# A change to a kernel

A Trainium2 kernel in raw Bass. Each change is traced through the code before it is run; then its result is given, and at the end why.

## The inputs

From the reference program:

~~~python
D_MODEL = 1024
BATCH = 1
SEQ = 256
DEPTH = 2
ATTN_HEAD_DIM = 64
ATTN_HEADS = D_MODEL // (2 * ATTN_HEAD_DIM)
ATTN_WIDTH = ATTN_HEADS * 2 * ATTN_HEAD_DIM
Q_BLOCK = 128
NUM_BUCKETS = 32
MAX_EXACT = NUM_BUCKETS // 2
MAX_DISTANCE = 128
SSD_D_INNER = 2 * D_MODEL
SSD_HEAD_DIM = 64
SSD_HEADS = SSD_D_INNER // SSD_HEAD_DIM
SSD_GROUPS = 4
SSD_D_STATE = 128
SSD_CONV = 4
SSD_CHUNK = 128
SSD_CONV_DIM = SSD_D_INNER + 2 * SSD_GROUPS * SSD_D_STATE
SSD_IN_DIM = 2 * SSD_D_INNER + 2 * SSD_GROUPS * SSD_D_STATE + SSD_HEADS
FFN_DIM = D_MODEL * 7 // 2
N_EXPERTS = 8
TOP_K = 2
NORM_EPS = 1e-6
kernel_name = "hybrid_diffattn_ssd_moe"
_drawn_inputs = setup_inputs
def setup_inputs(seed: int = 0) -> dict:
    key = jax.random.key(seed)
    ks = iter(jax.random.split(key, 40))
    n_even = (DEPTH + 1) // 2
    n_odd = DEPTH // 2
    def nrm(shape, scale):
        return jax.random.normal(next(ks), shape, jnp.float32) * scale
    def gain(shape):
        return 1.0 + nrm(shape, 0.02)
    dt0 = jnp.exp(jax.random.uniform(next(ks), (n_odd, SSD_HEADS), jnp.float32)
                  * (math.log(0.1) - math.log(0.001)) + math.log(0.001))
    dt_bias = dt0 + jnp.log(-jnp.expm1(-dt0))
    a_log = jnp.log(jax.random.uniform(next(ks), (n_odd, SSD_HEADS), jnp.float32, minval=1.0, maxval=16.0))
    return {
        "x": nrm((BATCH, SEQ, D_MODEL), 1.0),
        "rel_bias": nrm((NUM_BUCKETS, ATTN_HEADS), 0.5),
        "norm_mix": gain((DEPTH, D_MODEL)),
        "norm_ffn": gain((DEPTH, D_MODEL)),
        "attn_w_in": nrm((n_even, D_MODEL, 3 * ATTN_WIDTH), D_MODEL ** -0.5),
        "attn_q_gain": gain((n_even, ATTN_HEAD_DIM)),
        "attn_k_gain": gain((n_even, ATTN_HEAD_DIM)),
        "attn_lambda": nrm((n_even, 4, ATTN_HEAD_DIM), 0.1),
        "attn_subln": gain((n_even, 2 * ATTN_HEAD_DIM)),
        "attn_w_out": nrm((n_even, ATTN_WIDTH, D_MODEL), ATTN_WIDTH ** -0.5),
        "ffn_w_gate": nrm((n_even, D_MODEL, FFN_DIM), D_MODEL ** -0.5),
        "ffn_w_up": nrm((n_even, D_MODEL, FFN_DIM), D_MODEL ** -0.5),
        "ffn_w_down": nrm((n_even, FFN_DIM, D_MODEL), FFN_DIM ** -0.5),
        "ssd_w_in": nrm((n_odd, D_MODEL, SSD_IN_DIM), D_MODEL ** -0.5),
        "ssd_conv_w": nrm((n_odd, SSD_CONV, SSD_CONV_DIM), SSD_CONV ** -0.5),
        "ssd_conv_b": nrm((n_odd, SSD_CONV_DIM), 0.02),
        "ssd_dt_bias": dt_bias,
        "ssd_a_log": a_log,
        "ssd_d": gain((n_odd, SSD_HEADS)),
        "ssd_norm": gain((n_odd, SSD_D_INNER)),
        "ssd_w_out": nrm((n_odd, SSD_D_INNER, D_MODEL), SSD_D_INNER ** -0.5),
        "moe_router": nrm((n_odd, D_MODEL, N_EXPERTS), D_MODEL ** -0.5),
        "moe_w_gate": nrm((n_odd, N_EXPERTS, D_MODEL, FFN_DIM), D_MODEL ** -0.5),
        "moe_w_up": nrm((n_odd, N_EXPERTS, D_MODEL, FFN_DIM), D_MODEL ** -0.5),
        "moe_w_down": nrm((n_odd, N_EXPERTS, FFN_DIM, D_MODEL), FFN_DIM ** -0.5),
    }
def setup_inputs(seed=0):
    import zlib
    import numpy as np
    out = dict(_drawn_inputs(seed))
    spreads = {}
    factors = {}
    for name, (base, spread) in spreads.items():
        noise = np.random.default_rng([zlib.crc32(name.encode()), seed]).standard_normal(out[name].shape)
        drawn = base * np.exp(spread * noise) if base else spread * noise
        out[name] = __import__('jax').numpy.asarray(drawn.astype(out[name].dtype))
    for name, factor in factors.items():
        out[name] = (out[name] * factor).astype(out[name].dtype)
    return out
~~~

## The kernel

This version passes the check below. Parts that the changes do not touch are left out, as marked.

~~~python
import math
from contextlib import ExitStack
import numpy as np
import concourse.bass as bass
from concourse import mybir
F32 = mybir.dt.float32
F32R = mybir.dt.float32r
I32 = mybir.dt.int32
ALU = mybir.AluOpType
ACT = mybir.ActivationFunctionType
AX_X = mybir.AxisListType.X
P = 128
D = 1024
KD = D // P
T = 256
TT = T // P
# ... lines 17 to 25 left out
E = 8
SLOTS = 96
PASSES = 3
JOBS = E * PASSES
# ... lines 30 to 46 left out
NORM_MIX, NORM_FFN, CONV_B, SSD_NORM, SUBLN, Q_GAIN, K_GAIN = 0, 16, 32, 56, 72, 73, 74
# ... lines 48 to 84 left out
class Chain:
    def __init__(self, eng, sem):
        self.eng, self.sem, self.n = eng, sem, 0
    def link(self, ins):
        self.n += 1
        ins.then_inc(self.sem, 1)
        self.eng.wait_ge(self.sem, self.n)
class Banks:
    def __init__(self, full, free, tile_end):
        self.full, self.free, self.tile_end = full, free, tile_end
        self.count, self.fulls = [0] * 8, [0] * 8
        self.at = {}
    def plan(self, name, bank, tile=None):
        self.at[name] = (bank, self.count[bank], self.fulls[bank], tile)
        self.count[bank] += 1
        self.fulls[bank] += tile is None
    def claim(self, pe, name):
        b, k = self.at[name][:2]
        if k:
            pe.wait_ge(self.free[b], k)
# ... lines 105 to 113 left out
    def release(self, ins, name):
        ins.then_inc(self.free[self.at[name][0]], 1)
    def released(self, eng, name):
        b, k = self.at[name][:2]
        eng.wait_ge(self.free[b], k + 1)
# ... lines 119 to 150 left out
        tiles += [("gate", c), ("up", c)]
        if c:
            tiles.append(("down", c - 1))
    tiles.append(("down", NC_F - 1))
    return tiles
def hybrid_trunk(nc, x, rel_bias, norm_mix, norm_ffn, attn_w_in, attn_q_gain, attn_k_gain, attn_lambda,
# ... lines 157 to 161 left out
    ND = len(DT)
    ET = expert_tiles()
    EXPERT = {name: m for m, name in enumerate(ET)}
    NE = len(ET)
    assert NE % RING == 0
    with ExitStack() as ctx:
        def sb(name, shape, dt=F32):
            return ctx.enter_context(nc.sbuf_tensor(name, shape, dt))
        def sem(name):
            return ctx.enter_context(nc.semaphore(name))
        cst = sb("cst", [P, NCONST])
        colA = sb("colA", [P, 96])
        colB = sb("colB", [P, 80])
        rows = sb("rows", [P, 2, P])
        dcol = sb("dcol", [P, 16])
        small = sb("small", [P, 64])
# ... lines 178 to 180 left out
        tables = sb("tables", [P, 768])
# ... lines 182 to 190 left out
        hTg = act_parts(2048, 2, KD, SLOTS)
# ... lines 192 to 201 left out
        def carve(spec, region, at, end):
            got = []
            for shape in spec:
                n = int(np.prod(shape))
                v = region[:, at:at + n]
                if len(shape) > 1:
                    names = " ".join("abc"[:len(shape)])
                    v = v.rearrange(f"p ({names}) -> p {names}", **{"abc"[i]: s for i, s in enumerate(shape)})
                got.append(v)
                at += n
            assert at <= end, (at, end)
            return got
# ... lines 214 to 217 left out
        hid, sg = carve([(2, 4 * T), (4, 512)], *LAYER)
        hid = hid.rearrange("p b (f t) -> p b f t", f=4)
        (xsT, BT, CT, xd, xw, Bn, cbm, stS, dec, eC, cvb, wdt, dtv, dta, da, acs, w0, alog, rg) = carve(
            [(16, T), (4, T), (4, T), (2, 2 * 512), (2, 512), (2, P), (2, 2 * P), (2, 512), (4, 512), (2, 512),
             (2, 512), (KD, SH), (TT, SH), (TT, SH), (TT, SH), (TT, SH), (SH,), (2, SH), (2, T)], *LAYER)
# ... lines 223 to 225 left out
        hankel = slot_mem(3)[:, TT * D:SLOT].rearrange("p (h t) -> p h t", h=HEADS)
        AT = slot_mem(3)[:, 0:HEADS * 384].rearrange("p (h n) -> p h n", h=HEADS)
        onehot, ubias = tables[0:BUCKETS + 1, 0:NDIST], tables[0:HEADS, 384:384 + NDIST]
        scratch = nc.dram_tensor("bias_by_distance", (HEADS, 512), F32).ap()
        h_rows = nc.dram_tensor("h_rows", (T, D), F32).ap()
# ... lines 231 to 238 stand in the diff
        squared = small[:, 46:48]
        dense_in_slot = [sum(1 for n in range(1, ND) if DENSE_SLOT[n % DENSE_RING] == s) for s in range(RING)]
        def weights_landed(eng, n, q):
            slot = DENSE_SLOT[n % DENSE_RING]
            if n == 0:
# ... lines 244 to 246 left out
        def expert_landed(eng, tile, job):
            m = EXPERT[tile]
# ... lines 249 to 254 left out
        def C(name, n=P):
            a, b = CONSTS[name]
            return cst[0:n, a:b]
        bank = [ctx.enter_context(nc.psum_tensor(f"bank{b}", [P, 512], F32)) for b in range(8)]
        full = [sem(f"full{b}") for b in range(8)]
        free = [sem(f"free{b}") for b in range(8)]
        w_hi, w_lo = sem("w_hi"), sem("w_lo")
        w_used = sem("w_used")
        def dense_tile_end(eng, tile):
            eng.wait_ge(w_used, 4 * DENSE[tile] + 4)
# ... lines 265 to 273 left out
        for at in range(28):
# ... lines 275 to 324 left out
        XNAT_BANK = {0: 5, 2: 6, 1: 7, 3: 0}
# ... lines 326 to 341 left out
        WQ = 4 * ND
        EXPERT_BUFFER = [(WQ + i) % SPLITS for i in range(SPLITS)]
        def tile_finished(eng, tile, job):
            eng.wait_ge(w_used, job * 4 * NE + (WQ + 4 * EXPERT[tile] + 4))
# ... lines 346 to 349 left out
        def job_claim(eng, name, job):
            b, k = J.at[name][:2]
            eng.wait_ge(free[b], job * USES[b] + (BASE[b] + k))
        def job_released(eng, name, job):
            b, k = J.at[name][:2]
            eng.wait_ge(free[b], job * USES[b] + (BASE[b] + k + 1))
# ... lines 356 to 374 left out
        router_ready, in_gain_row, rows_ready = sem("router_ready"), sem("in_gain_row"), sem("rows_ready")
        token_rate, rate_ready = sem("token_rate"), sem("rate_ready")
# ... lines 377 to 386 left out
            "xw_ready", "arg1_ready", "dec_ready", "m_ready", "ce_ready"))
        cbm_ready = sem("cbm_ready")
        z_silu, gated, y_sq, y_rstd, y_ready = (sem(n) for n in ("z_silu", "gated", "y_sq", "y_rstd", "y_ready"))
        top_diff, top_exp, sel_ready, flag_ready = (sem(n) for n in ("top_diff", "top_exp", "sel_ready", "flag_ready"))
        place_ready = sem("place_ready")
# ... lines 392 to 398 stand in the diff
        table_ready = sem("table_ready")
        def cols(w, c0):
            return w[:, c0:c0 + 512].rearrange("(k p) n -> p k n", p=P)
        def rws(w, t):
            return w[512 * t:512 * (t + 1), :].rearrange("(k p) n -> p k n", p=P)
# ... lines 404 to 429 left out
        def _(sp):
# ... lines 431 to 444 left out
            sp.dma_start(small[0:SH, 16:17], ssd_d[0].rearrange("(n a) -> n a", a=1)).then_inc(in_misc, 16)
            sp.dma_start(relb[0:BUCKETS, :], rel_bias).then_inc(in_misc, 16)
            sp.dma_start(onehot[:, :], hot).then_inc(in_misc, 16)
            sp.dma_start(lam_in, attn_lambda.rearrange("o a d -> o (a d)").broadcast_to([P, 4 * HD])).then_inc(in_lam, 16)
# ... lines 449 to 455 left out
            def job_tiles(e, job, first):
                for m, (kind, c) in enumerate(ET):
                    slot = EXPERT_SLOT[m % RING]
                    if not first or m >= RING:
                        sp.wait_ge(w_lo, job * 4 * NE + (WQ + 4 * (m - RING + 1)))
# ... lines 461 to 477 left out
        def _(pool):
# ... lines 479 to 486 left out
            pool.dma_start(alog[:, 0, :], ssd_a_log[0:1, :].broadcast_to([P, SH])).then_inc(in_dt, 16)
            pool.dma_start(alog[:, 1, :], ssd_dt_bias[0:1, :].broadcast_to([P, SH])).then_inc(in_dt, 16)
            pool.dma_start(router[:, :, :], moe_router[0].rearrange("(k p) n -> p k n", p=P)).then_inc(in_router, 16)
# ... lines 490 to 504 left out
            for g in range(GROUPS):
# ... lines 506 to 508 left out
                nc.gpsimd.tensor_tensor(xw[:, g % 2, :].rearrange("p (h d) -> p h d", d=HD),
                                        xd[:, g % 2, 0:512].rearrange("p (h d) -> p h d", d=HD),
                                        w0[:, g * HPG:(g + 1) * HPG].unsqueeze(2).broadcast_to([P, HPG, HD]),
                                        ALU.mult).then_inc(xw_ready, 1)
                for half in range(2):
                    B.released(pool, ("ab", g, half, 1))
                    nc.gpsimd.tensor_tensor(eC[:, half, :].rearrange("p (h l) -> p h l", l=P),
                                            eC[:, half, :].rearrange("p (h l) -> p h l", l=P),
                                            CT[:, g, P:T].unsqueeze(1).broadcast_to([P, 4, P]),
                                            ALU.mult).then_inc(ce_ready, 1)
            for i in XNAT_BANK:
                B.released(pool, ("xnat", i))
# ... lines 521 to 533 stand in the diff
            pool.wait_ge(summed, 16)
            def add_rows(job):
                pool.wait_ge(y_ready_e, 2 * (job + 2))
                if job:
                    pool.wait_ge(summed, 16 * (job + 1))
                pool.indirect_dma_start(out[0], bass.IndirectOffsetOnAxis(this_token, 0), ynat[0:SLOTS, :], None,
                                        compute_op=ALU.add).then_inc(summed, 16)
            def fetch_rows(job):
# ... lines 542 to 544 left out
                pool.indirect_dma_start(hrow[0:SLOTS, :], None, h_rows, bass.IndirectOffsetOnAxis(next_token, 0))\
# ... lines 546 to 554 left out
            with pool.If(more > 0):
                jobs(E, JOBS)
                add_rows(JOBS - 1)
                pool.wait_ge(summed, 16 * (JOBS + 1))
                pool.wait_ge(in_hrow, 16 * JOBS)
            with pool.Else():
                add_rows(E - 1)
                pool.wait_ge(summed, 16 * (E + 1))
                pool.wait_ge(in_hrow, 16 * E)
        @block.tensor
        def _(pe):
# ... lines 566 to 598 left out
            def keep_busy(b, products, width=512, moving=cst):
                for _ in range(products):
                    mm(bank[b][:, 0:width], C("ident"), moving[:, 0:width], True, True)
            def project(tile, banks, q, fresh=None):
# ... lines 603 to 615 left out
                last.then_inc(w_used, 1)
            def down(acc, tile, first, last_tile, between=None):
# ... lines 618 to 625 left out
                for q in range(4):
# ... lines 627 to 642 left out
                    last.then_inc(w_used, 1)
# ... lines 644 to 702 left out
            for t in range(6):
                tile = DT[t]
                for q in range(4):
# ... lines 706 to 711 left out
                    else:
# ... lines 713 to 721 left out
                        last.then_inc(w_used, 1)
# ... lines 723 to 835 left out
            for b in range(4):
                B.released(pe, ("ssd_acc", b))
                for k in (2 * b, 2 * b + 1):
                    for tt in range(TT):
                        last = mm(bank[4][:, tt * P:(tt + 1) * P], xT[:, k, tt * P:(tt + 1) * P],
                                  router[:, k, :].unsqueeze(1).broadcast_to([P, P // E, E]),
                                  k == 0 and tt == 0, k == KD - 1 and tt == TT - 1, True)
            B.finish(last, "logits")
            for i in XNAT_BANK:
                B.claim(pe, ("xnat", i))
                for k in range(4):
# ... lines 847 to 853 stand in the diff
            mm(bank[2][:, 0:2 * E], C("before"), sel[:, 0:2 * E], True, False)
            mm(bank[2][:, E:2 * E], C("ones"), sel[:, 0:E], False, True)
            mm(bank[2][:, 2 * E:3 * E], C("ones"), sel[:, 0:E], True, False)
            B.finish(mm(bank[2][:, 2 * E:3 * E], C("ones"), sel[:, E:2 * E], False, True), "rank")
            keep_busy(3, 2, T)
            def gather_first():
                pe.wait_ge(place_ready, 1)
                for half in range(2):
                    b = 1 + 2 * half
                    for tt in range(TT):
                        B.released(pe, ("xnat", 2 * tt + half))
# ... lines 865 to 888 left out
            def job_body(job, first=False):
                def split_products(tile, act, o, first, last_one, between=None):
                    m = EXPERT[tile]
                    for q in range(4):
                        if between:
                            between(q)
                        pe.wait_ge(w_lo, job * 4 * NE + (WQ + 4 * m + q + 1))
# ... lines 896 to 901 left out
                        last.then_inc(w_used, 1)
# ... lines 903 to 908 left out
                def down_chunk(c, between=None):
# ... lines 910 to 912 left out
                    split_products(("down", c), lambda q, j, part: ehidT[:, c % 2, part, q, :],
                                   lambda j: bank[4 + j][0:SLOTS, :],
                                   lambda q, j: c == 0 and q == 0, lambda q, j: c == NC_F - 1 and q == 3, between)
                def turn_hidden(c):
                    job_claim(pe, ("hidT", c), job)
                    pe.wait_ge(hid_ready, job * NC_F + (c + 1))
                    for j in range(4):
                        last = nc.tensor.transpose(bank[6][:, j * SLOTS:(j + 1) * SLOTS], ehid[0:SLOTS, j * P:(j + 1) * P],
                                                   cst[0:SLOTS, 0:SLOTS])
                    last.then_inc(full[6], 1)
                def half_gathered(q):
                    if q % 2 == 0:
                        pe.wait_ge(free[1 + q], job * USES[1 + q] + BASE[1 + q])
# ... lines 926 to 932 stand in the diff
                    if c:
                        turn_hidden(c - 1)
                    projected("up", c, 2 + c % 2, list_inside if first and c == 0 else None)
                    if c == 2:
                        job_claim(pe, "list", job)
# ... lines 938 to 959 left out
        def _(act):
            chain = Chain(act, act_step)
            fn = nc.scalar.activation
# ... lines 963 to 975 left out
            def squares(n):
                for b in range(4):
                    B.released(act, (SUMMED[n], b))
                    fn(sqT[:, 2 * b:2 * b + 2, :], xT[:, 2 * b:2 * b + 2, :], ACT.Square).then_inc(sq_ready, 1)
            def token_rms(n, width):
# ... lines 981 to 985 left out
                fn(rstd[:, 0:width], rstd[:, 0:width], ACT.Exp, scale=-0.5).then_inc(rstd_ready, 1)
            def split(n, q):
# ... lines 988 to 992 left out
                if i >= SPLITS:
                    act.wait_ge(w_used, i - SPLITS + 1)
# ... lines 995 to 1001 left out
            def copy_v(t):
                for tt in range(TT):
                    B.ready(act, ("v", 2 * t + tt))
                    act.wait_ge(rstd_ready, 1)
                    B.release(fn(V[:, tt, t * 512:(t + 1) * 512], bank[2 * t + tt][:, :], ACT.Identity,
                                 scale=rstd[:, T + tt:T + tt + 1]), ("v", 2 * t + tt))
            def attention(at):
                if at in SQUARES_AT:
                    for hf in range(2):
# ... lines 1011 to 1014 left out
                        fn(sqb[:, hf, :].rearrange("p (a t) -> p a t", a=2), qk_at(i), ACT.Square).then_inc(qk_sq, 1)
# ... lines 1016 to 1021 left out
                if at in QK_MEAN_AT:
                    for hf in range(2):
# ... lines 1024 to 1029 left out
                        fn(rq[:, hf, :], rq[:, hf, :], ACT.Exp, scale=-0.5).then_inc(qk_rstd, 1)
# ... lines 1031 to 1044 left out
                if at in VALUES_AT:
                    b = VALUES_AT[at]
                    B.ready(act, ("o", b))
                    fn(qT[:, 2 * b:2 * b + 2, :], bank[VALUES_BANK[b]][:, :], ACT.Square).then_inc(o_sq, 1)
                if at in O_MEAN_AT:
# ... lines 1050 to 1053 left out
                    fn(qT[:, 2 * b:2 * b + 2, :], qT[:, 2 * b:2 * b + 2, :], ACT.Exp, scale=-0.5).then_inc(o_rstd, 1)
# ... lines 1055 to 1059 left out
            def silu_gate(c):
                for hf in range(2):
                    B.released(act, ("g", c, hf))
                    fn(sg[:, 2 * (c % 2) + hf, :], sg[:, 2 * (c % 2) + hf, :], ACT.Silu).then_inc(gate_silu_done, 1)
# ... lines 1064 to 1079 left out
            def conv_silu(k):
# ... lines 1081 to 1083 left out
                fn(dest[:, at:at + 2, :], cvb[:, k % 2, :], ACT.Silu).then_inc(conv_out, 1)
            def ssd_decays():
                act.wait_ge(in_dt, 48)
                fn(alog[:, 0, :], alog[:, 0, :], ACT.Exp).then_inc(a_exp, 1)
                act.wait_ge(sp_abs, 1)
                chain.link(fn(dta[:, :, :], dta[:, :, :], ACT.Exp, scale=-1.0))
                fn(dta[:, :, :], dta[:, :, :], ACT.Ln, bias=C("one")).then_inc(sp_ln, 1)
            def core(g):
# ... lines 1092 to 1095 left out
                for half in range(2):
                    for c in range(TT):
# ... lines 1098 to 1101 left out
                        fn(dec[:, 2 * half + c, :], dec[:, 2 * half + c, :], ACT.Exp).then_inc(dec_ready, 1)
# ... lines 1103 to 1106 left out
            def gate_silu(groups):
                for g in groups:
                    for hf in range(2):
                        B.released(act, ("z", g, hf))
                    fn(zr[:, 4 * g:4 * g + 4, :], zr[:, 4 * g:4 * g + 4, :], ACT.Silu).then_inc(z_silu, 1)
            def gated_squares(groups):
                for g in groups:
                    act.wait_ge(gated, g + 1)
                    fn(zr[:, 4 * g:4 * g + 4, :], xsT[:, 4 * g:4 * g + 4, :], ACT.Square).then_inc(y_sq, 1)
            def y_rms(g):
# ... lines 1117 to 1121 left out
                fn(rg[:, g % 2, :], rg[:, g % 2, :], ACT.Exp, scale=-0.5).then_inc(y_rstd, 1)
# ... lines 1123 to 1143 left out
            for n, (kind, t) in enumerate(DT):
# ... lines 1145 to 1161 left out
                if before == ("ssd_c", 0):
                    act.wait_ge(w0_arg, 1)
                    fn(w0, w0, ACT.Exp).then_inc(w0_ready, 1)
# ... lines 1165 to 1228 left out
                if n == 0:
                    act.wait_ge(lam_dot, 2)
                    fn(small[:, 22:24], small[:, 20:22], ACT.Exp).then_inc(lam_exp, 1)
# ... lines 1232 to 1250 left out
            def router_turns():
                for i, b in XNAT_BANK.items():
                    B.ready(act, ("xnat", i))
                    B.release(nc.scalar.copy(xnat[:, i // 2, (i % 2) * 512:(i % 2 + 1) * 512], bank[b][:, :]), ("xnat", i))
                for tt in range(TT):
                    B.released(act, ("xnat", 2 * tt))
                    B.released(act, ("xnat", 2 * tt + 1))
                    last = fn((esg[:, :, :].rearrange("p a n -> p (a n)"), ynat)[tt], xnat[:, tt, :], ACT.Square,
                              accum_out=squared[:, tt:tt + 1])
                chain.link(last)
                chain.link(fn(squared, squared, ACT.Ln, bias=C("eps"), scale=1.0 / D))
                fn(cj[:, :, JOBS + 1], squared, ACT.Exp, scale=-0.5).then_inc(token_rate, 1)
            def gathered_first():
                for half in range(2):
# ... lines 1265 to 1273 stand in the diff
                nc.scalar.preload_act_table(ACT.Silu)
            def gathered(job):
                for half in range(2):
                    gather_ready(act, half, job)
                    nc.scalar.copy(hTg[:, 0, 4 * half:4 * half + 4, :], bank[1 + 2 * half][:, 0:4 * SLOTS])\
                        .then_inc(hg_hi, 1)
            def copy_result(job):
                act.wait_ge(w_used, job * 4 * NE + WQ)
                act.wait_ge(this_ready, job + 1)
                act.wait_ge(rows_ready, 4)
                for half in range(2):
                    fn(ynat[0:SLOTS, half * 512:(half + 1) * 512], bank[4 + half][0:SLOTS, :], ACT.Identity,
                       scale=this_weight).then_inc(y_ready_e, 1)
            def job_body(job, first=False):
                def split(tile):
                    w = expert_landed(act, tile, job)
                    for q in range(4):
                        if tile == ET[0] and q == 1 and not first:
# ... lines 1292 to 1301 stand in the diff
                for tile in ET:
                    kind, c = tile
                    split(tile)
# ... lines 1305 to 1315 stand in the diff
                            gathered_first()
                            second_weight()
                            nc.scalar.copy(small[:, 32:33], small[:, 24:25]).then_inc(y_ready_e, 2)
                        else:
                            copy_result(job)
# ... lines 1321 to 1325 left out
            with act.If(more > 0):
                with act.Fori(E, JOBS) as job:
# ... lines 1328 to 1330 left out
        def _(dve):
            chain = Chain(dve, dve_step)
            link = chain.link
            V_ = nc.vector
            tt_, ts_, stt = V_.tensor_tensor, V_.tensor_scalar, V_.scalar_tensor_tensor
# ... lines 1336 to 1338 left out
            def bias_and_skip_tables():
                dve.wait_ge(in_const, 16)
                dve.wait_ge(in_misc, 16 * N_MISC)
                V_.memset(relb[BUCKETS:BUCKETS + 1, :], MASKED).then_inc(relb_set, 1)
                ts_(small[0:SH, 0:16], C("pair_of", SH), small[0:SH, 16:17], None, ALU.mult).then_inc(relb_set, 1)
            def lam_products():
                dve.wait_ge(in_lam, 16)
                for j in range(2):
                    V_.tensor_tensor_reduce(lam_in[:, 2 * j * HD:(2 * j + 1) * HD], lam_in[:, 2 * j * HD:(2 * j + 1) * HD],
                                            lam_in[:, (2 * j + 1) * HD:(2 * j + 2) * HD], 1.0, 0.0, ALU.mult, ALU.add,
                                            small[:, 20 + j:21 + j]).then_inc(lam_dot, 1)
# ... lines 1350 to 1377 left out
            def split(n, q):
# ... lines 1379 to 1387 left out
                tt_(lo, quarter(w, q), hi.bitcast(F32), ALU.subtract).then_inc(w_lo, 1)
            def input_lo(tile, src):
                place, i = row_input(tile)
                dve.wait_ge(in_hi, i + 1)
                tt_(place[:, 1], src, place[:, 0].bitcast(F32), ALU.subtract).then_inc(in_lo, 1)
            def lam():
                dve.wait_ge(lam_exp, 1)
                link(tt_(small[:, 24:25], small[:, 23:24], small[:, 22:23], ALU.subtract))
                ts_(small[:, 24:25], small[:, 24:25], -LAMBDA_INIT, None, ALU.add).then_inc(lam_ready, 1)
            def scores(at):
                if at in SCORES_AT:
# ... lines 1399 to 1417 left out
                    ts_(s[:, 4:8], s[:, 0:4], -1.0, None, ALU.mult).then_inc(logit_ready, 1)
            def attention(at):
# ... lines 1420 to 1453 left out
                if at in O_SCALE_AT:
# ... lines 1455 to 1462 left out
                    V_.tensor_copy(small[:, 31:32], small[:, 24:25]).then_inc(o_ready, 1)
                    dve.wait_ge(o_hi, b + 1)
                    place = in2[b - b % 2][:, :, 2 * (b % 2):2 * (b % 2) + 2, :]
                    tt_(place[:, 1], oT[:, pair, :], place[:, 0].bitcast(F32), ALU.subtract).then_inc(o_lo, 1)
# ... lines 1467 to 1500 left out
            def decay_sums():
# ... lines 1502 to 1505 left out
                V_.tensor_copy(small[:, 31:32], small[:, 24:25]).then_inc(w0_arg, 1)
# ... lines 1507 to 1524 left out
            def core_inputs(g):
                for c in range(TT):
# ... lines 1527 to 1533 left out
                    if c == 0:
# ... lines 1535 to 1537 left out
                        tt_(cbm[:, g % 2, :].rearrange("p (c l) -> p c l", l=P),
                            bank[6][:, 0:T].rearrange("p (c l) -> p c l", l=P),
                            C("upto").unsqueeze(1).broadcast_to([P, TT, P]), ALU.mult).then_inc(cbm_ready, 1)
# ... lines 1541 to 1576 left out
            def gate(groups):
# ... lines 1578 to 1597 left out
            for n, (kind, t) in enumerate(DT):
# ... lines 1599 to 1696 left out
                if before == ("ssd_z", 1):
                    gate([1])
                if before == ("ssd_z", 3):
                    gate([2, 3])
                if before == ("ssd_out", 0):
                    y_lo(3)
            def first_lo(q):
                w = expert_landed(dve, ET[0], 0)
                dve.wait_ge(w_hi, WQ + q + 1)
                hi, lo = (wsplit[:, EXPERT_BUFFER[q], part, :].rearrange("p (k n) -> p k n", n=w.shape[2])
                          for part in range(2))
                tt_(lo, quarter(w, q), hi.bitcast(F32), ALU.subtract).then_inc(w_lo, 1)
            first_lo(0)
            for b in range(4):
# ... lines 1711 to 1747 stand in the diff
                last.then_inc(place_ready, 1)
            def pass_places():
                link(V_.tensor_reduce(tw[:, 0, E:E + 1], bank[2][:, 2 * E:3 * E], AX_X, ALU.max))
                B.release(ts_(flag[:, 0:1], tw[:, 0, E:E + 1], float(SLOTS), None, ALU.is_gt), "rank")
                B.released(dve, "rank")
                V_.tensor_copy(flag[:, 1:2], flag[:, 0:1]).then_inc(flag_ready, 1)
            rate = cj[:, :, JOBS + 1]
            under = per_expert(tw[:, 7, :])
            w1, w2, den = tw[:, 8, 0:TT], tw[:, 9, 0:TT], tw[:, 10, 0:TT]
            def rated_difference():
                dve.wait_ge(token_rate, 1)
                tt_(tw[:, 0, 0:TT], tw[:, 0, 0:TT], rate, ALU.mult).then_inc(top_diff, 1)
# ... lines 1760 to 1765 left out
            def two_weights():
                dve.wait_ge(top_exp, 1)
                link(ts_(den, tw[:, 1, 0:TT], 1.0, None, ALU.add))
                link(V_.reciprocal(w1, den))
                link(tt_(w1, w1, rate, ALU.mult))
                link(tt_(w2, w1, tw[:, 1, 0:TT], ALU.mult))
            def combined_weights():
                tt_(comb, oh1, w1.unsqueeze(2).broadcast_to([P, TT, E]), ALU.mult)
                link(tt_(tmp, oh2, w2.unsqueeze(2).broadcast_to([P, TT, E]), ALU.mult))
                link(tt_(comb, comb, tmp, ALU.add))
                V_.tensor_copy(cj[:, :, 1:1 + E], comb)
                for p in range(1, PASSES):
                    link(ts_(under, place, float(p * SLOTS), None, ALU.is_ge))
                    link(tt_(cj[:, :, 1 + p * E:1 + (p + 1) * E], comb, under, ALU.mult))
                V_.memset(this_weight, 0.0).then_inc(this_ready, 1)
                V_.tensor_copy(cj[:, :, 0:1], C("token").unsqueeze(2)).then_inc(table_ready, 1)
# ... lines 1782 to 1791 stand in the diff
                    last.then_inc(free[b], 1)
            def first_list():
                B.ready(dve, "list0")
                V_.tensor_copy(this_rate, bank[7][0:SLOTS, JOBS + 1:JOBS + 2]).then_inc(rate_ready, 1)
                V_.tensor_copy(next_token, bank[7][0:SLOTS, 0:1])
                B.release(V_.tensor_copy(next_weight, bank[7][0:SLOTS, 1:2]), "list0")
                B.released(dve, "list0")
                V_.tensor_copy(small[:, 31:32], small[:, 24:25]).then_inc(list_ready, 1)
            def take_rate(job):
                dve.wait_ge(list_ready, job + 1)
                V_.tensor_copy(this_rate, next_rate).then_inc(rate_ready, 1)
            def gathered(job):
                for half in range(2):
                    gather_ready(dve, half, job)
                    dve.wait_ge(hg_hi, job * 2 + (half + 1))
                    b = 1 + 2 * half
                    o = hTg[:, :, 4 * half:4 * half + 4, :]
                    tt_(o[:, 1], bank[b][:, 0:4 * SLOTS].rearrange("p (k n) -> p k n", k=4), o[:, 0].bitcast(F32),
                        ALU.subtract).then_inc(free[b], 1)
            def take_list(job):
                dve.wait_ge(summed, job * 16 + 16)
                dve.wait_ge(list_ready, job + 1)
                V_.tensor_copy(this_token, next_token)
                V_.tensor_copy(this_weight, next_weight).then_inc(this_ready, 1)
            def next_list(job):
                job_ready(dve, "list", job)
                dve.wait_ge(this_ready, job + 2)
                dve.wait_ge(rate_ready, job + 1)
                V_.tensor_copy(next_rate, bank[7][0:SLOTS, JOBS + 1:JOBS + 2])
                V_.tensor_copy(next_token, bank[7][0:SLOTS, 0:1])
                V_.tensor_copy(next_weight, bank[7][0:SLOTS, bass.ds(job + 2, 1)]).then_inc(free[7], 1)
                job_released(dve, "list", job)
                V_.tensor_copy(small[:, 31:32], small[:, 24:25]).then_inc(list_ready, 1)
            def job_body(job, first=False):
                def split(tile):
                    w = expert_landed(dve, tile, job)
                    for q in range(4):
                        if tile == ET[0] and q == 1:
                            gathered(job)
                        if first and tile == ("up", 0) and q == 1:
                            two_weights()
                        if first and tile == ("up", 0) and q == 2:
# ... lines 1834 to 1836 left out
                        n = 4 * EXPERT[tile] + q
                        dve.wait_ge(w_hi, job * 4 * NE + (WQ + n + 1))
                        hi, lo = (wsplit[:, EXPERT_BUFFER[n % SPLITS], part, :].rearrange("p (k n) -> p k n", n=w.shape[2])
                                  for part in range(2))
                        tt_(lo, quarter(w, q), hi.bitcast(F32), ALU.subtract).then_inc(w_lo, 1)
                def hidden(c):
                    job_released(dve, ("g", c), job)
                    tile_finished(dve, ("up", c), job)
                    if c:
                        job_ready(dve, ("hidT", c - 1), job)
                    tt_(ehid[0:SLOTS, :], esg[0:SLOTS, c % 2, :], bank[2 + c % 2][0:SLOTS, :], ALU.mult)\
                        .then_inc(hid_ready, 1)
                def hidden_lo(c):
# ... lines 1850 to 1860 stand in the diff
                        take_rate(job)
                    if kind == "up" and c:
                        hidden_lo(c - 1)
                    if tile == ("up", 1):
                        take_list(job)
                        places(job + 1)
                    if tile == ("up", 3):
                        next_list(job)
                    if tile == ("gate", 1):
                        hidden(0)
                    elif kind == "down" and c < NC_F - 1:
# ... lines 1872 to 1904 left out
~~~

## The check

Each version is built for the chip and then run in the instruction-level simulator with its race detector on. The run must end, and the outputs must be finite and agree with the reference within bounds. A version can fail by a data race, a semaphore race, a deadlock, NaN or inf, wrong values, a read of memory that it has not written, or a refusal by the build. The simulator fills memory that was never written with NaN and refuses most reads of bytes that still belong to an earlier tile.

## Change 1, to the kernel above

~~~diff
--- before.py
+++ after.py
@@ -231,8 +231,9 @@
         xnat, hrow, ynat = carve([(TT, D), (D,), (D,)], mem, HEAD, SLOT_AT)
         gain_row = ynat
         ehid, esg, Pm = carve([(512,), (2, 512), (TT, SLOTS)], mem, 0, HEAD)
-        lg, oh, tw, rj, cj, router = carve(
-            [(TT, E), (4, TT * E), (12, TT * E), (TT, JOBS + 1), (TT, JOBS + 2), (KD, E)], tables, 0, 768)
+        lg, oh, tw, rj, cj, router, lower, beats = carve(
+            [(TT, E), (4, TT * E), (12, TT * E), (TT, JOBS + 1), (TT, JOBS + 2), (KD, E), (E, E), (TT * E, 2, E)],
+            tables, 0, 768)
         next_token, this_token = flag[0:SLOTS, 2:3], flag[0:SLOTS, 3:4]
         next_weight, this_weight = small[0:SLOTS, 41:42], small[0:SLOTS, 42:43]
         next_rate, this_rate = small[0:SLOTS, 43:44], small[0:SLOTS, 44:45]
@@ -392,7 +393,7 @@
         list_ready, this_ready = sem("list_ready"), sem("this_ready")
         in_h_rows, in_hrow = sem("in_h_rows"), sem("in_hrow")
         summed = sem("summed")
-        hg_hi = sem("hg_hi")
+        hg_hi, hg_block = sem("hg_hi"), sem("hg_block")
         hid_hi = sem("hid_hi")
         hid_ready = sem("hid_ready")
         y_ready_e = sem("y_ready_e")
@@ -521,13 +522,6 @@
             pool.dma_start(out[0].rearrange("(a p) n -> p a n", p=P), xnat[:, :, :]).then_inc(summed, 16)
             pool.wait_ge(token_rate, 1)
             pool.dma_start(gain_row, norm_ffn[1:2, :].broadcast_to([P, D])).then_inc(in_gain_row, 16)
-            pool.wait_ge(in_gain_row, 16)
-            pool.wait_ge(summed, 16)
-            pool.wait_ge(w_used, WQ + 4 * EXPERT["gate", 2])
-            for i in XNAT_BANK:
-                at = (slice(None), i // 2, slice((i % 2) * 512, (i % 2 + 1) * 512))
-                nc.gpsimd.tensor_tensor(xnat[at], xnat[at], gain_row[:, (i % 2) * 512:(i % 2 + 1) * 512],
-                                        ALU.mult).then_inc(rows_ready, 1)
             pool.wait_ge(rows_ready, 4)
             pool.dma_start(h_rows.rearrange("(a p) n -> p a n", p=P), xnat[:, :, :]).then_inc(in_h_rows, 16)
             pool.wait_ge(in_h_rows, 16)
@@ -847,7 +841,6 @@
                     last = nc.tensor.transpose(bank[XNAT_BANK[i]][:, k * P:(k + 1) * P],
                                                xT[:, 4 * (i % 2) + k, (i // 2) * P:(i // 2 + 1) * P], C("ident"))
                 B.finish(last, ("xnat", i))
-            keep_busy(3, 2, T)
             B.claim(pe, "rank")
             pe.wait_ge(sel_ready, 1)
             sel = oh[:, 2, :]
@@ -926,7 +919,7 @@
                 def list_inside(q):
                     if q == 0:
                         B.released(pe, "rank")
-                    if q == 2:
+                    if q == 3:
                         first_list()
                 for c in range(NC_F):
                     projected("gate", c, c % 2, None if c else half_gathered)
@@ -1265,9 +1258,9 @@
                     gather_ready(act, half, 0)
                     for q in range(4):
                         d = 4 * half + q
-                        last = fn(hTg[:, 0, d, :], bank[1 + 2 * half][:, q * SLOTS:(q + 1) * SLOTS], ACT.Identity,
-                                  scale=colB[:, NORM_FFN + KD + d:NORM_FFN + KD + d + 1])
-                    last.then_inc(hg_hi, 1)
+                        fn(hTg[:, 0, d, :], bank[1 + 2 * half][:, q * SLOTS:(q + 1) * SLOTS], ACT.Identity,
+                           scale=colB[:, NORM_FFN + KD + d:NORM_FFN + KD + d + 1])\
+                            .then_inc(hg_hi if q == 3 else hg_block, 1)
             def second_weight():
                 act.wait_ge(top_diff, 1)
                 fn(tw[:, 1, 0:TT], tw[:, 0, 0:TT], ACT.Exp).then_inc(top_exp, 1)
@@ -1292,10 +1285,18 @@
                             gathered(job)
                         if tile == ET[-1] and q == 2:
                             hidden_hi(NC_F - 1)
+                        if first and tile == ("gate", 1) and q == 2:
+                            silu_gate(0)
                         n = 4 * EXPERT[tile] + q
                         act.wait_ge(w_used, job * 4 * NE + (WQ + n - SPLITS + 1))
                         nc.scalar.copy(wsplit[:, EXPERT_BUFFER[n % SPLITS], 0, :].rearrange("p (k n) -> p k n", n=w.shape[2]),
                                        quarter(w, q)).then_inc(w_hi, 1)
+                def silu_gate(c):
+                    tile_finished(act, ("gate", c), job)
+                    if c == 0:
+                        act.wait_ge(rate_ready, job + 1)
+                    fn(esg[0:SLOTS, c % 2, :], bank[c % 2][0:SLOTS, :], ACT.Silu, scale=this_rate)\
+                        .then_inc(free[c % 2], 1)
                 def hidden_hi(c):
                     job_ready(act, ("hidT", c), job)
                     nc.scalar.copy(ehidT[:, c % 2, 0, :, :], bank[6][:, 0:4 * SLOTS]).then_inc(hid_hi, 1)
@@ -1305,11 +1306,8 @@
                     if kind == "up":
                         if c:
                             hidden_hi(c - 1)
-                        tile_finished(act, ("gate", c), job)
-                        if c == 0:
-                            act.wait_ge(rate_ready, job + 1)
-                        fn(esg[0:SLOTS, c % 2, :], bank[c % 2][0:SLOTS, :], ACT.Silu, scale=this_rate)\
-                            .then_inc(free[c % 2], 1)
+                        if c or not first:
+                            silu_gate(c)
                     if tile == ("gate", 0):
                         if first:
                             router_turns()
@@ -1711,37 +1709,51 @@
                 residual("ssd_acc", b)
             def per_expert(v):
                 return v.rearrange("p (t e) -> p t e", e=E)
+            order = C("rank_of")
+            tt_(lower, order.unsqueeze(1).broadcast_to([P, E, E]), order.unsqueeze(2).broadcast_to([P, E, E]), ALU.is_gt)
             B.ready(dve, "logits")
             lg_ = lg[:, :, :]
             B.release(V_.tensor_copy(lg_, bank[4][:, 0:TT * P].rearrange("p (t e) -> p t e", e=P)[:, :, 0:E]), "logits")
             B.released(dve, "logits")
-            order = C("rank_of").unsqueeze(1).broadcast_to([P, TT, E])
             tmp = per_expert(tw[:, 2, :])
-            def best(v, oh_k, m_k, s_k):
-                link(V_.tensor_reduce(m_k, v, AX_X, ALU.max))
-                link(tt_(tmp, v, m_k.unsqueeze(2).broadcast_to([P, TT, E]), ALU.is_ge))
-                link(tt_(tmp, tmp, order, ALU.mult))
-                link(V_.tensor_reduce(s_k, tmp, AX_X, ALU.max))
-                link(tt_(oh_k, order, s_k.unsqueeze(2).broadcast_to([P, TT, E]), ALU.is_equal))
             oh1, oh2, sel, comb = (per_expert(oh[:, j, :]) for j in range(4))
-            m1, m2, s1, s2 = (tw[:, 3 + j, 0:TT] for j in range(4))
-            best(lg_, oh1, m1, s1)
+            m1, m2 = tw[:, 3, 0:TT], tw[:, 4, 0:TT]
+            flat = lg.rearrange("p t e -> p (t e)")
+            ones_e = flat.unsqueeze(2).broadcast_to([P, TT * E, E])
+            better, equal = beats[:, :, 0, :], beats[:, :, 1, :]
+            for tt in range(TT):
+                mine = slice(tt * E, (tt + 1) * E)
+                tt_(better[:, mine, :], lg[:, tt, :].unsqueeze(1).broadcast_to([P, E, E]), ones_e[:, mine, :], ALU.is_gt)
+                last = tt_(equal[:, mine, :], lg[:, tt, :].unsqueeze(1).broadcast_to([P, E, E]), ones_e[:, mine, :],
+                           ALU.is_equal)
+            link(last)
+            for tt in range(TT):
+                mine = slice(tt * E, (tt + 1) * E)
+                last = tt_(equal[:, mine, :], equal[:, mine, :], lower, ALU.mult)
+            link(last)
+            above = oh[:, 3, :]
+            link(V_.tensor_reduce(above, beats.rearrange("p n a f -> p n (a f)"), AX_X, ALU.add))
+            link(ts_(oh[:, 2, :], above, 2.0, None, ALU.is_lt))
+            V_.tensor_copy(small[:, 30:31], small[:, 24:25]).then_inc(sel_ready, 1)
+            token = C("token").unsqueeze(2).broadcast_to([P, TT, E])
+            sign, rest, rest_token, at = (per_expert(tw[:, j, :]) for j in (11, 2, 5, 6))
+            ts_(sign, sel, 2.0, -1.0, ALU.mult, ALU.add)
+            ts_(rest, sel, -1.0, 1.0, ALU.mult, ALU.add)
+            ts_(oh[:, 0, :], above, 1.0, None, ALU.is_lt)
+            link(V_.tensor_reduce(m1, lg_, AX_X, ALU.max))
             lg2 = per_expert(tw[:, 7, :])
+            tt_(rest_token, rest, token, ALU.mult)
+            tt_(oh2, sel, oh1, ALU.subtract)
             link(stt(out=lg2, in0=oh1, scalar=-3e38, in1=lg_, op0=ALU.mult, op1=ALU.add))
-            best(lg2, oh2, m2, s2)
-            tt_(sel, oh1, oh2, ALU.add).then_inc(sel_ready, 1)
+            link(V_.tensor_reduce(m2, lg2, AX_X, ALU.max))
             link(tt_(tw[:, 0, 0:TT], m2, m1, ALU.subtract))
             B.ready(dve, "rank")
-            dve.wait_ge(sel_ready, 1)
             ahead = bank[2][:, 0:2 * E].rearrange("p (t e) -> p t e", e=E)
-            token = C("token").unsqueeze(2).broadcast_to([P, TT, E])
-            behind = per_expert(tw[:, 11, :])
-            link(tt_(behind, bank[2][:, 2 * E:3 * E].unsqueeze(1).broadcast_to([P, TT, E]), token, ALU.add))
-            stt(out=tmp, in0=ahead, scalar=2.0, in1=behind, op0=ALU.mult, op1=ALU.subtract)
-            link(stt(out=behind, in0=ahead, scalar=-1.0, in1=behind, op0=ALU.mult, op1=ALU.add))
-            link(tt_(tmp, tmp, sel, ALU.mult))
+            tt_(at, ahead, sign, ALU.mult)
+            link(tt_(rest, bank[2][:, 2 * E:3 * E].unsqueeze(1).broadcast_to([P, TT, E]), rest, ALU.mult))
+            link(tt_(at, at, rest, ALU.add))
             place = rj[:, :, 0:E]
-            link(tt_(place, behind, tmp, ALU.add))
+            link(tt_(place, at, rest_token, ALU.add))
             def places(job):
                 for tt in range(TT):
                     last = ts_(Pm[:, tt, :], C("slot_no"), rj[:, tt, bass.ds(job, 1)], None, ALU.is_equal)
@@ -1782,10 +1794,13 @@
             def gathered_first():
                 for half in range(2):
                     gather_ready(dve, half, 0)
-                    dve.wait_ge(hg_hi, half + 1)
                     b = 1 + 2 * half
                     for q in range(4):
                         d = 4 * half + q
+                        if q == 3:
+                            dve.wait_ge(hg_hi, half + 1)
+                        else:
+                            dve.wait_ge(hg_block, 3 * half + q + 1)
                         last = stt(out=hTg[:, 1, d, :], in0=bank[b][:, q * SLOTS:(q + 1) * SLOTS],
                                    scalar=colB[:, NORM_FFN + KD + d:NORM_FFN + KD + d + 1],
                                    in1=hTg[:, 0, d, :].bitcast(F32), op0=ALU.mult, op1=ALU.subtract)
@@ -1850,11 +1865,20 @@
                     dve.wait_ge(hid_hi, job * NC_F + (c + 1))
                     tt_(ehidT[:, c % 2, 1, :, :], bank[6][:, 0:4 * SLOTS].rearrange("p (k n) -> p k n", k=4),
                         ehidT[:, c % 2, 0, :, :].bitcast(F32), ALU.subtract).then_inc(free[6], 1)
+                def rows_times_gain(i):
+                    dve.wait_ge(in_gain_row, 16)
+                    dve.wait_ge(summed, 16)
+                    at = (slice(None), i // 2, slice((i % 2) * 512, (i % 2 + 1) * 512))
+                    tt_(xnat[at], xnat[at], gain_row[:, (i % 2) * 512:(i % 2 + 1) * 512], ALU.mult)\
+                        .then_inc(rows_ready, 1)
+                ROWS_BEHIND = {("up", 2): 0, ("down", 1): 1, ("gate", 3): 2, ("up", 3): 3}
                 for tile in ET:
                     kind, c = tile
                     if first and tile == ET[0]:
                         continue
                     split(tile)
+                    if first and tile in ROWS_BEHIND:
+                        rows_times_gain(ROWS_BEHIND[tile])
                     if first and tile == ("up", 0):
                         first_list()
                     if tile == ET[0]:
~~~

### Trace

1. The hunks, in order.
   - `carve` on `tables`: adds `lower` (E,E) and `beats` (16,2,8).
   - New semaphore `hg_block`.
   - Pool loses its gain multiply and the waits `in_gain_row`, `summed`, `w_used`.
   - PE drops one `keep_busy(3, 2, T)`; `first_list()` moves from q 2 to q 3.
   - ACT `gathered_first`: the first three blocks of each half increment `hg_block`, the fourth `hg_hi`. The first job's `silu_gate(0)` moves into `("gate", 1)`, q 2.
   - DVE: top-2 by counting in `oh`, `tw`, `beats`; place arithmetic reordered over bank 2; per-block waits in `gathered_first`; gain multiply on `xnat` added.

2. Space in `tables`, in elements: 16 + 64 + 192 + 50 + 52 + 64 + 64 + 256 = 758, within 768. `lower` is 438:502 and `beats` 502:758. Both reach into the old `ubias` span, whose DMA read is in left-out lines. The attention work that consumes that table precedes this on DVE, and no printed line contradicts the order.

3. Is anything in the new tables read unwritten? `lower` is written whole from `C("rank_of")`, with `lower[e,f] = order[f] > order[e]`. For tt 0 then 1, `better[n,f] = lg[f] > lg[n]` fills rows 0:8 and 8:16, and `equal` does the same. Both halves of `beats` are therefore written before the reduce. `link(last)` waits on the last compare before `equal` is multiplied in place, and a second link precedes the reduce. DVE is strict FIFO, and `lower` has several instructions and waits between its write and its read. Each broadcast is [P,8,8]. The reduce takes [P,16,16] to the 16 columns of `above`.

4. Is the selection the same? `above` is 0 for the maximum, with ties going to the larger `rank_of`, which is the old rule. `sel = above < 2`, `oh1 = above < 1`, `oh2 = sel - oh1`. `above` shares `oh[:, 3]` with `comb`, but `combined_weights` writes it much later, behind `link` waits that follow the last read of `above`. `link` waits for `sel`, then the copy to `small[:, 30:31]` raises `sel_ready` to 1 for PE. The copy's source, `small[:, 24:25]`, was written by `lam`. No printed line gives column 30 another owner.

5. Scratch rows: `sign` 11, `rest` 2, `rest_token` 5, `at` 6, m1 3, m2 4, lg2 7. All are distinct. The link on the m1 reduce stands between the writes of `rest` and `oh1` and their next reads; the link on `lg2` precedes m2. Each of the two PSUM operations has one PSUM input. Selected: `ahead*1 + 0 + 0`. Unselected: `-ahead + total + token`. The old formula gives `ahead` and `total + token - ahead`, so the values agree. `rest_token` is written before `rest` is overwritten, and two links precede `place`.

6. Can the moved gain multiply meet a stale or busy buffer? On DVE it runs behind `up 2`, `down 1`, `gate 3`, `up 3`, so 4 increments reach `rows_ready` for the waits of Pool and ACT. `gain_row` is covered by `in_gain_row` 16, and the output DMA's read of `xnat` by `summed` 16. The removed `w_used` wait protected PE's gather reads of `xnat`. DVE has already passed `gather_ready` for both halves, and `tile_finished(dve, ("up", 0), job)` in `hidden(0)`. ACT's reads of `xnat` lie before `token_rate`, on which DVE waited. `ynat` is not rewritten until `copy_result`, behind `act.wait_ge(rows_ready, 4)`.

7. Can Pool's later start close a cycle? Pool holds at `rows_ready` 4, which DVE reaches after `split(("up", 3))` and before `next_list(0)`. DVE's waits there are `in_gain_row` and `summed`, from DMAs that Pool issues before that wait. `add_rows` comes later, so `summed` stands at 16 during the first job. No cycle.

8. Can the move of `first_list` and of `silu_gate(0)` deadlock? PE at `up 0`, q 3 has needed `w_lo` of q 0 to 2 and, at q 0, the release of `rank`. The printed table work comes from `two_weights` at q 1 and the left-out lines at q 2, before the split of q 2. DVE finishes `split(("up", 0))`, then `first_list()` raises `rate_ready`, before `gate 1`. ACT at `gate 1`, q 2 waits for `gate 0` finished and `rate_ready` 1. What both need of ACT, such as the `gate 0` and `up 0` pieces, ACT has already issued. DVE's `hidden(0)` comes after its `gate 1` split and then meets `free[0]`. The old site is skipped by `if c or not first`, so bank 0 gets one release. `silu_gate` resolves to the function local to `job_body`.

9. `hg_block` counts: half 0 waits for 1, 2, 3, half 1 for 4, 5, 6; `hg_hi` stays 1 and 2. One ACT queue makes all the increments, so each threshold has one meeting. Each `hTg[:, 0, d]` is written before DVE reads it. Later jobs wait for `job * 2 + half + 1`, still consistent.

10. Do ACT and DVE now touch one bank at once? Yes: after block 0, DVE reads bank 1 columns 0:96 while ACT may read 96:192, unordered. Before, DVE waited until ACT had left the bank. The Trainium skill's PSUM page says that two engines on one bank and quadrant collide on the device even when both only read, at disjoint columns. Both accesses are reads, so no byte depends on their order: as a data race there is none. Whether the simulator flags read against read in a bank is not shown by the code. PE writes neither bank until `last.then_inc(free[b], 1)`, so no write is involved.

11. The dropped `keep_busy(3, 2, T)` wrote only dummy products to bank 3. The second call remains, and the gather writes that bank afterwards.

12. Weighing: values, space, counts and waits all close. The riskiest new access is the shared read of banks 1 and 3 in `gathered_first`. For bytes it is closed by `dve.wait_ge(hg_block, 3 * half + q + 1)`, yet it remains a bank overlap of two reads. If the check counts that, a bank conflict is the first failure; otherwise nothing printed fails. The forecast is a pass, with that reservation.

Verdict before the run: it passes the check (chance of passing: 60 in 100).

### Result

The version failed with a data race.

~~~text
PsumBankConflict: PSUM bank conflict (core 0): DVE READ(bank1) and the earlier Activation READ(bank1) both use PSUM bank 1, partitions 0-31, and nothing orders them: the earlier instruction is Activation instruction #436 and engine DVE is only synchronized with Activation instructions through #433.
Prior Instruction I-9333 : ACT Activation out=[dt.float32r@split_mem_set+10528:[[14336, 128], [1, 96]]] in=[dt.float32@bank1_set+288:[[512, 128], [1, 96]], 0, dt.float32@colB_set+27:[[80, 128], [1, 1]], 0] func=ActivationFunctionType.Identity  update:S[hg_hi]++1
Current Instruction I-11772 : DVE TensorScalarPtr wait:S[hg_block]>=1 out=[dt.float32r@split_mem_set+11008:[[14336, 128], [1, 96]]] in=[dt.float32@bank1_set:[[512, 128], [1, 96]], dt.float32@colB_set+24:[[80, 128], [1, 1]], dt.float32@split_mem_set+10240:[[14336, 128], [1, 96]]] op0=AluOpType.mult reverse0=False op1=AluOpType.subtract reverse1=False apply_transpose=False is_tensor_scalar_addr=False is_scalar_tensor_tensor=True is_tensor_tensor_scan=False negate_second_output=False 
~~~

## Trying a fix

Step 10 found this overlap but left its status open. Activation #436 is block q 3 (`bank1_set+288`, 3 × 96); DVE's q 0 read, after `hg_block` 1, is ordered only through #433. DVE must wait for the half's `hg_hi`; `hg_block` then serves nothing.

~~~diff
--- before.py
+++ after.py
@@ -394,5 +394,5 @@
         in_h_rows, in_hrow = sem("in_h_rows"), sem("in_hrow")
         summed = sem("summed")
-        hg_hi, hg_block = sem("hg_hi"), sem("hg_block")
+        hg_hi = sem("hg_hi")
         hid_hi = sem("hid_hi")
         hid_ready = sem("hid_ready")
@@ -1259,7 +1259,7 @@
                     for q in range(4):
                         d = 4 * half + q
-                        fn(hTg[:, 0, d, :], bank[1 + 2 * half][:, q * SLOTS:(q + 1) * SLOTS], ACT.Identity,
-                           scale=colB[:, NORM_FFN + KD + d:NORM_FFN + KD + d + 1])\
-                            .then_inc(hg_hi if q == 3 else hg_block, 1)
+                        last = fn(hTg[:, 0, d, :], bank[1 + 2 * half][:, q * SLOTS:(q + 1) * SLOTS], ACT.Identity,
+                                  scale=colB[:, NORM_FFN + KD + d:NORM_FFN + KD + d + 1])
+                    last.then_inc(hg_hi, 1)
             def second_weight():
                 act.wait_ge(top_diff, 1)
@@ -1795,11 +1795,8 @@
                 for half in range(2):
                     gather_ready(dve, half, 0)
+                    dve.wait_ge(hg_hi, half + 1)
                     b = 1 + 2 * half
                     for q in range(4):
                         d = 4 * half + q
-                        if q == 3:
-                            dve.wait_ge(hg_hi, half + 1)
-                        else:
-                            dve.wait_ge(hg_block, 3 * half + q + 1)
                         last = stt(out=hTg[:, 1, d, :], in0=bank[b][:, q * SLOTS:(q + 1) * SLOTS],
                                    scalar=colB[:, NORM_FFN + KD + d:NORM_FFN + KD + d + 1],
~~~

DVE enters bank 1, and likewise bank 3, only after ACT's fourth block there, so neither bank has two readers at once. `hg_hi` still reaches 1 and 2, as later jobs expect, and no ACT wait is added, so no new cycle appears. The remaining risk is a second fault hidden behind this one, in the moved gain multiply or the tables' reused space; printed waits cover the former. A pass is likely. Chance of passing: 83 in 100.

The patched version passed the check.

The run confirms that waiting for a half's `hg_hi` before DVE's first block cures the overlap, for bank 1 and likewise bank 3; the patched version was not run on a chip. What is given up is the block-by-block overlap of ACT and DVE within a half, with `hg_block`. DVE on bank 1 may still overlap ACT on bank 3. The failing and the passing version differ only in `hg_block` and these waits, so the two runs together place the reported fault there; the other hunks passed together, and none was tested alone.

## Why change 1 failed

The deciding rule is the Trainium skill's PSUM page: two engines must not access one bank and quadrant at once, reads included. Before the change, `dve.wait_ge(hg_hi, half + 1)` ahead of the block loop kept DVE out until ACT had left the bank. A chip would be harmed if the streams overlapped in time: the page measured `PSUM_COLLISION` for such reads, mostly with wrong data returned.

The trace in hindsight. Step 10 found the pair and the rule, then set them aside: "Both accesses are reads, so no byte depends on their order: as a data race there is none." That counts a race by bytes, while the page cited in the same step forbids the two reads whatever bytes they touch. The check as printed does not name bank conflicts, but with a race detector on, an unordered pair that the page forbids was reason to expect a failure.

Step 9 counted the thresholds correctly, but a `hg_block` threshold shows only that ACT has finished the blocks counted so far, not that it has left the bank. Step 12 named a bank conflict as the possible first failure and still forecast a pass; its "values, space, counts and waits all close" is false for the waits, which left the two engines' reads of a bank unordered.

To carry over. Where two of TensorE, ScalarE and VectorE access one PSUM bank and quadrant, every pair of accesses by different engines needs an order, reads and disjoint columns included. A wait may be split into finer ones only if no such pair is left unordered.
